# A change to a kernel

A Trainium2 kernel in raw Bass. Each change is traced through the code before it is run; then its result is given, and at the end why.

## The inputs

From the reference program:

~~~python
D_MODEL = 1024
BATCH = 1
SEQ = 1024
DEPTH = 1
CONV_DIM = D_MODEL
CONV_KERNEL = 31
POOL_DIM = D_MODEL
POOL_WINDOWS = (2, 4, 8, 16)
N_POOL_GROUPS = len(POOL_WINDOWS)
POOL_GROUP_DIM = POOL_DIM // N_POOL_GROUPS
POOL_OUT_GROUP_DIM = D_MODEL // N_POOL_GROUPS
D_FF = 2816
FFN_KERNEL = 3
IN_COLS = 2 * CONV_DIM + POOL_DIM + 2 * D_MODEL
EPS = 1e-6
kernel_name = "hybrid_gated_conformer_pool_block"
_drawn_inputs = setup_inputs
def setup_inputs(seed: int = 0) -> dict:
    key = jax.random.key(seed)
    ks = jax.random.split(key, 20)
    f32 = jnp.float32
    nrm = lambda k, shape: jax.random.normal(k, shape, f32)
    L, D = DEPTH, D_MODEL
    return {
        "x": nrm(ks[0], (BATCH, SEQ, D)),
        "w_in": nrm(ks[1], (L, D, IN_COLS)) * D ** -0.5,
        "b_in": nrm(ks[2], (L, IN_COLS)) * 0.02,
        "conv_dw_w": nrm(ks[3], (L, CONV_KERNEL, CONV_DIM)) * CONV_KERNEL ** -0.5,
        "conv_dw_b": nrm(ks[4], (L, CONV_DIM)) * 0.02,
        "conv_ln_g": 1.0 + 0.05 * nrm(ks[5], (L, CONV_DIM)),
        "conv_ln_b": 0.02 * nrm(ks[6], (L, CONV_DIM)),
        "conv_w_out": nrm(ks[7], (L, CONV_DIM, D)) * CONV_DIM ** -0.5,
        "pool_w": nrm(ks[8], (L, N_POOL_GROUPS, POOL_GROUP_DIM, POOL_OUT_GROUP_DIM)) * POOL_GROUP_DIM ** -0.5,
        "pool_scale": 1.0 + 0.05 * nrm(ks[9], (L, D)),
        "mix_w_out": nrm(ks[10], (L, D, D)) * D ** -0.5,
        "norm_mix": 1.0 + 0.05 * nrm(ks[11], (L, D)),
        "ffn_w_up": nrm(ks[12], (L, D, 2 * D_FF)) * D ** -0.5,
        "ffn_dw_w": nrm(ks[13], (L, FFN_KERNEL, 2 * D_FF)) * FFN_KERNEL ** -0.5,
        "ffn_dw_b": nrm(ks[14], (L, 2 * D_FF)) * 0.02,
        "ffn_w_down": nrm(ks[15], (L, D_FF, D)) * D_FF ** -0.5,
        "norm_ffn": 1.0 + 0.05 * nrm(ks[16], (L, D)),
        "norm_final": 1.0 + 0.05 * nrm(ks[17], (D,)),
    }
def setup_inputs(seed=0):
    import zlib
    import numpy as np
    out = dict(_drawn_inputs(seed))
    spreads = {}
    factors = {'b_in': 6.445,
     'conv_dw_b': 4.413,
     'conv_ln_g': 2.858,
     'conv_ln_b': 8.0,
     'ffn_dw_b': 4.066,
     'pool_scale': 3.492,
     'norm_ffn': 2.711}
    for name, (base, spread) in spreads.items():
        noise = np.random.default_rng([zlib.crc32(name.encode()), seed]).standard_normal(out[name].shape)
        drawn = base * np.exp(spread * noise) if base else spread * noise
        out[name] = __import__('jax').numpy.asarray(drawn.astype(out[name].dtype))
    for name, factor in factors.items():
        out[name] = (out[name] * factor).astype(out[name].dtype)
    return out
~~~

## The kernel

This version passes the check below. Parts that the changes do not touch are left out, as marked.

~~~python
EPS = 1e-6
P = 128
SEQ = 1024
HALF = SEQ // 2
DM = 1024
KT = DM // P
TAPS = 31
PAD = TAPS - 1
WINDOWS = (2, 4, 8, 16)
NG = len(WINDOWS)
WPAD = max(WINDOWS)
D_FF = 2816
FT = D_FF // P
CH = 8 * P
CHUNK_PAIRS = 2
STEPS = FT // CHUNK_PAIRS
_cols = {}
_n = 0
for _name, _w in (("norm_mix", KT), ("b_in", 5 * KT), ("conv_w", KT * TAPS), ("conv_b", KT), ("ln_g", KT),
                  ("ln_b", KT), ("scale", KT), ("norm_ffn", KT), ("norm_final", KT),
                  ("ffn_w", 2 * FT * 3), ("ffn_b", 2 * FT), ("edge", NG * WPAD)):
    _cols[_name] = _n
    _n += _w
NPAR = _n
START = tuple((x[0], int(x[1])) for x in (
# ... lines 26 to 28 left out
def in_order():
    return list(START) + [(k, c) for c in range(PAIR0, KT) for k in "ab"]
CHUNK, TURN = {}, {}
# ... lines 32 to 36 left out
N_PAIRS, T_PAIRS = CHUNK["a", PAIR0] - 2 * PAIR0, TURN["a", PAIR0] - 2 * PAIR0
N_OUT = 5 * KT
N_MIX = N_OUT + KT
N_FFN = N_MIX + KT
UPC = 2 * CHUNK_PAIRS
DNC = 2
NCHUNKS = N_FFN + STEPS * (UPC + DNC)
BESIDE = {2: ["glu0"], 4: ["w0", "w1"], 5: ["glu1"], 8: ["lo0", "cs0"], 9: ["glu2"], 12: ["lo1", "cs1", "w2"],
# ... lines 45 to 48 left out
def build(nc, xT, wstream, pool_w, params, outT):
# ... lines 50 to 53 left out
    ACT = mybir.ActivationFunctionType
    ALU = mybir.AluOpType
    MEAN_AT = 5
    LAST_SQUARES = 2
    ctx = ExitStack()
    with ctx:
        def sb(name, cols, dt=f32):
            return ctx.enter_context(nc.sbuf_tensor(name, [P, cols], dt))
        def two_views(name_f32, name_f32r, cols):
            with nc.sbuf_tensor(name_f32, [P, cols], f32) as plain:
                pass
            return plain, sb(name_f32r, cols, f32r)
        def sem(name):
            return ctx.enter_context(nc.semaphore(name))
        def sems(*names):
            return [sem(n) for n in names]
        TS = KT * SEQ
        h_hi, h_lo = sb("h_hi", TS, f32r), sb("h_lo", TS, f32r)
        res = sb("res", TS)
        cv, cv_r = two_views("cv", "cv_r", TS)
# ... lines 74 to 76 left out
        GLW = PAD + SEQ + 2
        tmp = sb("tmp", 2 * GLW + 2 * SEQ + WPAD)
        par = sb("par", NPAR)
        eps = sb("eps", 1)
        mean_w = sb("mean_w", P)
        ps = ctx.enter_context(nc.psum_tensor("ps", [P, 4 * SEQ], f32))
        def slot(n, a=0, b=SEQ):
            return ps[:, n * SEQ + a:n * SEQ + b]
        def bank(n, a=0, b=HALF):
            return ps[:, n * HALF + a:n * HALF + b]
        def tile(t, i, a=0, b=SEQ):
            return t[:, bass.ds(i * SEQ + a, b - a)]
        def span(h):
            return h * HALF, (h + 1) * HALF
        def par1(name, i):
            return par[:, bass.ds(i + _cols[name], 1)]
        csum = tmp[:, 2 * GLW:2 * GLW + SEQ]
        sgb = tmp[:, 2 * GLW + SEQ:2 * GLW + 2 * SEQ]
        def glu(c, a, n=SEQ):
            return tmp[:, bass.ds((c % 2) * GLW + a, n)]
        sq = [tmp[:, i * GLW:i * GLW + SEQ] for i in range(2)]
        acc_a = [tmp[:, i * SEQ:(i + 1) * SEQ] for i in range(2)]
        acc_b = [tmp[:, (2 + i) * SEQ:(3 + i) * SEQ] for i in range(2)]
        n2_rinv = [tmp[:, h * GLW + HALF:h * GLW + SEQ] for h in range(2)]
        nt = [tmp[:, 2 * GLW + i * HALF:2 * GLW + (i + 1) * HALF] for i in (0, 2, 3, 1)]
        n1_sq = [[t[:, i * HALF:(i + 1) * HALF] for i in range(KT)] for t in (tmp, cv)]
        n1_nt = [cv[:, (8 + i) * HALF:(9 + i) * HALF] for i in range(4)]
        n1_rinv = [cv[:, (12 + h) * HALF:(13 + h) * HALF] for h in range(2)]
        nf_sq = [tmp[:, i * HALF:(i + 1) * HALF] for i in range(2)]
        nf_sum = tmp[:, 2 * HALF:3 * HALF]
        nf_rinv = [tmp[:, (3 + h) * HALF:(4 + h) * HALF] for h in range(2)]
        XW = WPAD + SEQ
        px = [cv[:, 6 * SEQ:6 * SEQ + XW], ga[:, 6 * SEQ:6 * SEQ + XW]]
        pst = [tmp[:, 2 * GLW + SEQ:2 * GLW + SEQ + XW], res[:, 6 * SEQ:6 * SEQ + XW]]
# ... lines 111 to 113 left out
        GW = 4 * P
# ... lines 115 to 118 left out
        x_loaded = [[sem(f"x_loaded{h}{q}") for q in range(2)] for h in range(2)]
        raw_loaded = [sem(f"raw_loaded{s}") for s in range(2)]
        split_go, w_hi_done, w_split, w_used = sems("split_go", "w_hi_done", "w_split", "w_used")
        consts, act_go = sems("consts", "act_go")
        s1_half, s1_out, pool_mm = sems("s1_half", "s1_out", "pool_mm")
        n1 = [{n: sem(f"n1_{h}_{n}") for n in ("sq_a", "sq_v", "sum", "var", "std", "rinv", "val", "hi", "lo_v", "lo_p")} for h in range(2)]
        pads, sums, pw_hi_done, pw_lo_done, p_mean, p_hi, p_lo = sems(
            "pads", "sums", "pw_hi_done", "pw_lo_done", "p_mean", "p_hi", "p_lo")
        val_out, glu_done, conv_tap, conv_last, cv_done, cs_done, gb_done = sems(
            "val_out", "glu_done", "conv_tap", "conv_last", "cv_done", "cs_done", "gb_done")
        ln = {n: sem("ln_" + n) for n in ("mean", "d", "sq", "sum", "var", "std", "rinv", "n", "z")}
        z_hi, z_lo = sems("z_hi", "z_lo")
        co_a, co_m, co_hi, co_lo = sems("co_a", "co_m", "co_hi", "co_lo")
        x1_done, mix_half = sems("x1_done", "mix_half")
        n2_sq, n2_sum = sems("n2_sq", "n2_sum")
        n2 = [{n: sem(f"n2_{h}_{n}") for n in ("var", "std", "rinv", "val", "hi", "lo_v", "lo_p")} for h in range(2)]
        f_acca, f_accb, f_ca1, f_ca, f_cb1, f_cb, f_gelu, f_g, f_hi, f_lo, dn_mm, dn_ev = sems(
            "f_acca", "f_accb", "f_ca1", "f_ca", "f_cb1", "f_cb", "f_gelu", "f_g", "f_hi", "f_lo", "dn_mm", "dn_ev")
        x2_mm, x2_done, last_gain, last_out = sems("x2_mm", "x2_done", "last_gain", "last_out")
        nf = [{n: sem(f"nf_{h}_{n}") for n in ("sq", "sum", "var", "std", "rinv", "out")} for h in range(2)]
        block = ctx.enter_context(nc.Block())
        def wait(eng, s, v):
            if not (isinstance(v, int) and v <= 0):
                eng.wait_ge(s, v)
        def out_of(turn):
            return 2 * turn + 2
        @block.sync
        def _(sp):
            x_s, x_d = res[:, :].rearrange("p (k n) -> p k n", k=KT), xT.rearrange("(k p) n -> p k n", p=P)
            for h in range(2):
                for q in range(2):
                    k, (a, b) = slice(4 * q, 4 * q + 4), span(h)
                    sp.dma_start(x_s[:, k, a:b], x_d[:, k, a:b]).then_inc(x_loaded[h][q], 16)
                if h == 0:
                    sp.dma_start(par[:, 0:KT], params[:, 0:KT]).then_inc(gain_loaded, 16)
                    for s in range(2):
                        sp.dma_start(raw[:, s * CH:(s + 1) * CH], wstream[s * P:(s + 1) * P, :]).then_inc(raw_loaded[s], 16)
            sp.dma_start(par[:, KT:], params[:, KT:]).then_inc(par_loaded, 16)
            with sp.Fori(1, NCHUNKS // 2) as i:
                for s in range(2):
                    sp.wait_ge(w_split, 2 * i + s - 1)
                    sp.dma_start(raw[:, s * CH:(s + 1) * CH],
                                 wstream[bass.ds((2 * i + s) * P, P), :]).then_inc(raw_loaded[s], 16)
            o_d = outT.rearrange("(k p) n -> p k n", p=P)
            for h in range(2):
                for q in range(4):
                    k, (a, b) = slice(2 * q, 2 * q + 2), span(h)
                    if h and q == 3:
                        sp.wait_ge(last_out, 2)
                    else:
                        sp.wait_ge(nf[h]["out"], 2 * (q + 1))
                    sp.dma_start(o_d[:, k, a:b], x_s[:, k, a:b]).then_inc(out_stored, 16)
            sp.wait_ge(out_stored, 128)
        @block.gpsimd
        def _(pool):
            pool.memset(mean_w[:, :], 1.0 / DM).then_inc(consts, 1)
            pool.memset(eps[:, :], EPS).then_inc(consts, 1)
            def split(n, s, i):
                pool.wait_ge(raw_loaded[s], 16 * (i + 1))
                wait(pool, w_used, n - 1)
                pool.sem_inc(split_go, 1)
                r, hi, lo = (t[:, s * CH:(s + 1) * CH] for t in (raw, w_hi, w_lo))
                pool.tensor_scalar(hi, r, 1.0, 0.0, ALU.mult, ALU.add).then_inc(w_hi_done, 1)
                pool.wait_ge(w_hi_done, n + 1)
                pool.tensor_tensor(lo, r, hi.bitcast(f32), ALU.subtract).then_inc(w_split, 1)
            def beside(what, i):
                if what == "glu":
# ... lines 186 to 209 left out
            LOOSE = max(BESIDE) // 2 + 1
            for n in range(2):
                split(n, n, 0)
            def low_halves(z, h, bufs):
                for k in range(1, KT, 2):
                    pool.wait_ge(z["hi"], k + 1)
                    pool.tensor_tensor(tile(h_lo, k, *span(h)), bufs[k % 4], tile(h_hi, k, *span(h)).bitcast(f32),
                                       ALU.subtract).then_inc(z["lo_p"], 1)
# ... lines 218 to 222 left out
                pool.tensor_tensor(n1_sq[1][0], n1_sq[1][0], n1_sq[1][k], ALU.add).then_inc(n1[1]["sum"], 1)
# ... lines 224 to 228 left out
            def splits(i0, i1):
                with pool.Fori(i0, i1) as i:
                    for s in range(2):
                        split(2 * i + s, s, i)
            splits(LOOSE, N_FFN // 2 + 1)
            for h in range(2):
                low_halves(n2[h], h, nt)
            splits(N_FFN // 2 + 1, NCHUNKS // 2)
            for h in range(2):
                n = KT - LAST_SQUARES * h
                for m in range(1, n):
                    pool.wait_ge(nf[h]["sq"], m + 1)
                    if m > 1:
                        pool.wait_ge(nf[h]["sum"], m - 1)
                    elif h:
                        pool.wait_ge(nf[0]["var"], 1)
                    pool.tensor_tensor(nf_sum, nf_sq[0] if m == 1 else nf_sum, nf_sq[m % 2], ALU.add).then_inc(nf[h]["sum"], 1)
            pool.wait_ge(nf[1]["sq"], KT)
            last = [tile(res, k, *span(1)) for k in range(KT - 2, KT)]
            for j in range(2):
                pool.tensor_scalar(last[j], last[j], par1("norm_final", KT - 2 + j), None, ALU.mult).then_inc(last_gain, 1)
            pool.wait_ge(nf[1]["rinv"], 1)
            for j in range(2):
                pool.wait_ge(last_gain, j + 1)
                pool.tensor_tensor(last[j], last[j], nf_rinv[1], ALU.mult).then_inc(last_out, 1)
        @block.scalar
        def _(act):
            def deviation(z, dst, var, halves=1):
                act.wait_ge(z["var"], halves)
                act.activation(dst, var, ACT.Sqrt, bias=eps[:, :]).then_inc(z["std"], 1)
            def square1(h, k):
                act.wait_ge(x_loaded[h][k // 4], 16)
                act.activation(n1_sq[h][k], tile(res, k, *span(h)), ACT.Square).then_inc(n1[h]["sq_a"], 1)
            def high1(h, k):
                act.wait_ge(n1[h]["val"], k + 1)
                act.activation(tile(h_hi, k, *span(h)), n1_nt[k % 4], ACT.Copy).then_inc(n1[h]["hi"], 1)
            for k in range(0, KT, 2):
                square1(0, k)
            act.wait_ge(consts, 2)
            deviation(n1[0], n1_rinv[0], bank(4))
            for k in range(KT):
                high1(0, k)
                square1(1, k)
            deviation(n1[1], n1_rinv[1], bank(6))
            for k in range(KT):
                high1(1, k)
            def hold(i):
                if not isinstance(i, int):
                    act.sem_inc(act_go, 1)
            act.wait_ge(n1[1]["lo_v"], KT // 2)
            act.wait_ge(n1[1]["lo_p"], KT // 2)
            act.wait_ge(par_loaded, 16)
            act.dma_start(pw_raw, pool_w).then_inc(pw_loaded, 16)
# ... lines 282 to 292 left out
            def gate(c, turn, n):
                if c == 6:
                    act.wait_ge(p_lo, 2 * NG)
                read_out(turn, w_used, n + 1, tile(cv, c), ACT.Sigmoid, bias=par1("b_in", KT + c))
            def gate_a(c, turn, n):
                read_out(turn, w_used, n + 1, tile(ga, c), ACT.Sigmoid, bias=par1("b_in", 3 * KT + c))
            def gate_b(c, turn, n):
                wait(act, gb_done, c)
                if isinstance(c, int) and c == 0:
                    act.wait_ge(p_mean, 2 * NG)
                read_out(turn, w_used, n + 1, sgb, ACT.Sigmoid, bias=par1("b_in", 4 * KT + c))
            def pool_in(t, turn, n):
                wait(act, p_lo, 2 * (t // 2))
                read_out(turn, w_used, n + 1, px[t % 2][:, WPAD:], ACT.Identity, bias=par1("b_in", 2 * KT + t))
# ... lines 307 to 311 left out
            def pool_out(g, turn):
                for m in range(2):
                    read_out(turn + m, pool_mm, 2 * g + m + 1, tile(res, 2 * g + m), ACT.Copy, scale=par1("scale", 2 * g + m))
# ... lines 315 to 325 left out
            def gate_pair(c):
                gate_a(c, 2 * c + T_PAIRS, 2 * c + N_PAIRS)
                gate_b(c, 2 * c + T_PAIRS + 1, 2 * c + N_PAIRS + 1)
            with act.Fori(PAIR0, MEAN_AT) as c:
                gate_pair(c)
            def ln_squares(c0, c1):
                for c in range(c0, c1):
                    act.wait_ge(ln["d"], c + 1)
                    wait(act, ln["sum"], c - 1)
                    act.activation(sq[c % 2], tile(cv, c), ACT.Square).then_inc(ln["sq"], 1)
            ln_squares(0, 4)
            gate_a(MEAN_AT, 2 * MEAN_AT + T_PAIRS, 2 * MEAN_AT + N_PAIRS)
            ln_squares(4, KT)
            gate_b(MEAN_AT, 2 * MEAN_AT + T_PAIRS + 1, 2 * MEAN_AT + N_PAIRS + 1)
            deviation(ln, csum, slot(3), 2)
            def ln_silu(c0, c1):
                for c in range(c0, c1):
                    act.wait_ge(ln["n"], c + 1)
                    act.activation(tile(cv, c), tile(cv, c), ACT.Silu, bias=par1("ln_b", c), scale=par1("ln_g", c)).then_inc(ln["z"], 1)
            gate_a(MEAN_AT + 1, 2 * (MEAN_AT + 1) + T_PAIRS, 2 * (MEAN_AT + 1) + N_PAIRS)
            ln_silu(0, 3)
# ... lines 347 to 369 left out
            for k in range(KT - 1):
                act.wait_ge(x1_done, k + 1)
                wait(act, n2_sum, k - 1)
                act.activation(sq[k % 2], tile(res, k), ACT.Square).then_inc(n2_sq, 1)
            act.wait_ge(n2_sum, KT - 2)
            for h in range(2):
                act.wait_ge(x1_done, KT + h)
                act.activation(sq[(KT - 1) % 2][:, h * HALF:(h + 1) * HALF], tile(res, KT - 1, *span(h)),
                               ACT.Square).then_inc(n2_sq, 1)
            for h in range(2):
                deviation(n2[h], n2_rinv[h], slot(2, *span(h)))
            for h in range(2):
                for k in range(KT):
                    act.wait_ge(n2[h]["val"], k + 1)
                    act.activation(tile(h_hi, k, *span(h)), nt[k % 4], ACT.Copy).then_inc(n2[h]["hi"], 1)
            def up(p, s, gs, n, dn_need):
                act.wait_ge(w_used, n + 1)
                wait(act, f_g, p - 1)
                act.activation(acc_a[s], slot(2 * s), ACT.Identity, bias=par1("ffn_b", p), scale=par1("ffn_w", p * 3 + 2)).then_inc(f_acca, 1)
                act.wait_ge(f_ca, p + 1)
                act.activation(acc_a[s], acc_a[s], ACT.Gelu_apprx_tanh).then_inc(f_gelu, 1)
                act.wait_ge(w_used, n + 2)
                wait(act, f_lo, p - 1)
                act.activation(acc_b[s], slot(2 * s + 1), ACT.Identity, bias=par1("ffn_b", p + FT), scale=par1("ffn_w", (p + FT) * 3 + 2)).then_inc(f_accb, 1)
                act.wait_ge(f_g, p + 1)
                if dn_need is not None:
                    act.wait_ge(w_used, dn_need)
                act.activation(tile(cv_r, gs), acc_b[s], ACT.Copy).then_inc(f_hi, 1)
# ... lines 398 to 410 left out
            for h in range(2):
                z = nf[h]
                for m in range(KT):
                    act.wait_ge(x2_done, h * KT + m + 1)
                    if m >= 2:
                        act.wait_ge(z["sum"], max(m - 2, 1))
                    elif h:
                        act.wait_ge(nf[0]["sum"], KT - 1)
                    act.activation(nf_sq[m % 2], tile(res, m, *span(h)), ACT.Square).then_inc(z["sq"], 1)
                    if h and m == 2:
                        deviation(nf[0], nf_rinv[0], bank(6))
            deviation(nf[1], nf_rinv[1], bank(7))
        @block.vector
        def _(dve):
            def invert(z, dst):
                dve.wait_ge(z["std"], 1)
                dve.reciprocal(dst, dst).then_inc(z["rinv"], 1)
            def normed(z, h, gain, rinv, bufs, fourth=None):
                dve.wait_ge(z["rinv"], 1)
                shared = z is not n1[0]
                lows = [0]
                def low(k):
                    if shared and k % 2:
                        return
                    dve.wait_ge(z["hi"], k + 1)
                    dve.tensor_tensor(tile(h_lo, k, *span(h)), bufs[k % 4], tile(h_hi, k, *span(h)).bitcast(f32),
                                      ALU.subtract).then_inc(z["lo_v"], 1)
                    lows[0] += 1
                for k in range(KT):
                    if k == 3 and fourth:
                        dve.wait_ge(*fourth)
                    if k >= 4:
                        if shared and k % 2:
                            dve.wait_ge(z["lo_p"], k // 2 - 1)
                        else:
                            dve.wait_ge(z["lo_v"], k // 2 - 1 if shared else k - 3)
                    dve.scalar_tensor_tensor(out=bufs[k % 4], in0=tile(res, k, *span(h)), scalar=par1(gain, k),
                                             in1=rinv, op0=ALU.mult, op1=ALU.mult).then_inc(z["val"], 1)
                    if k:
                        low(k - 1)
                low(KT - 1)
                dve.wait_ge(z["lo_v"], lows[0])
                if shared:
                    dve.wait_ge(z["lo_p"], KT // 2)
            for k in range(1, KT, 2):
                dve.wait_ge(x_loaded[0][k // 4], 16)
                dve.tensor_tensor(n1_sq[0][k], tile(res, k, *span(0)), tile(res, k, *span(0)), ALU.mult).then_inc(n1[0]["sq_v"], 1)
            dve.wait_ge(gain_loaded, 16)
            for h in range(2):
                invert(n1[h], n1_rinv[h])
                normed(n1[h], h, "norm_mix", n1_rinv[h], n1_nt)
            dve.wait_ge(par_loaded, 16)
            for c in range(2):
                dve.memset(glu(c, 0, PAD), 0.0).then_inc(pads, 1)
            dve.memset(csum, 0.0).then_inc(pads, 1)
            for t in px + pst:
                dve.memset(t[:, 0:WPAD], 0.0).then_inc(pads, 1)
# ... lines 468 to 517 left out
            def centre(c):
                dve.tensor_tensor(tile(cv, c), tile(cv, c), slot(2), ALU.subtract).then_inc(ln["d"], 1)
            def add_square(squared, summed, k):
                dve.wait_ge(squared, k + 1)
                wait(dve, summed, k)
                if k == 0:
                    dve.tensor_copy(csum, sq[0]).then_inc(summed, 1)
                else:
                    dve.tensor_tensor(csum, csum, sq[k % 2], ALU.add).then_inc(summed, 1)
            for c in range(KT):
                centre(c)
                if c:
                    add_square(ln["sq"], ln["sum"], c - 1)
            add_square(ln["sq"], ln["sum"], KT - 1)
            invert(ln, csum)
            dve.wait_ge(ln["rinv"], 1)
            for c in range(KT):
                dve.tensor_tensor(tile(cv, c), tile(cv, c), csum, ALU.mult).then_inc(ln["n"], 1)
            for h in range(2):
                for c in range(KT):
                    dve.wait_ge(z_hi, h * KT + c + 1)
# ... lines 539 to 557 left out
            for h in range(2):
                dve.wait_ge(*((mix_half, 1) if h == 0 else (w_used, N_FFN)))
                dve.tensor_tensor(tile(res, KT - 1, *span(h)), slot((KT - 1) % 2, *span(h)), tile(res, KT - 1, *span(h)),
                                  ALU.add).then_inc(x1_done, 1)
                if h == 0:
                    add_square(n2_sq, n2_sum, KT - 2)
            for h in range(2):
                invert(n2[h], n2_rinv[h])
                normed(n2[h], h, "norm_ffn", n2_rinv[h], nt, (n2[1]["var"], 1))
            def up(p, s, gs):
                for f, acc, started, first_tap, done, n in ((p, acc_a[s], f_acca, f_ca1, f_ca, 2 * s),
                                                            (p + FT, acc_b[s], f_accb, f_cb1, f_cb, 2 * s + 1)):
                    dve.wait_ge(started, p + 1)
                    for d, s_done in ((1, first_tap), (2, done)):
                        dve.scalar_tensor_tensor(out=acc[:, d:], in0=slot(n, 0, SEQ - d), scalar=par1("ffn_w", f * 3 + 2 - d),
                                                 in1=acc[:, d:], op0=ALU.mult, op1=ALU.add).then_inc(s_done, 1)
                        if d == 1:
                            dve.wait_ge(s_done, p + 1)
                dve.wait_ge(f_gelu, p + 1)
                dve.wait_ge(f_cb, p + 1)
                dve.tensor_tensor(acc_b[s], acc_a[s], acc_b[s], ALU.mult).then_inc(f_g, 1)
                dve.wait_ge(f_hi, p + 1)
                dve.tensor_tensor(tile(ga_r, gs), acc_b[s], tile(cv_r, gs).bitcast(f32), ALU.subtract).then_inc(f_lo, 1)
# ... lines 581 to 602 left out
            def last_add(h, m):
                dve.wait_ge(x2_mm, h * KT + m + 1)
                t = tile(res, m, *span(h))
                dve.tensor_tensor(t, bank((h * KT + m) % 6), t, ALU.add).then_inc(x2_done, 1)
            def final(h, k):
                if k == 0:
                    dve.wait_ge(nf[h]["rinv"], 1)
                t = tile(res, k, *span(h))
                dve.scalar_tensor_tensor(out=t, in0=t, scalar=par1("norm_final", k), in1=nf_rinv[h],
                                         op0=ALU.mult, op1=ALU.mult).then_inc(nf[h]["out"], 1)
            for m in range(KT):
                last_add(0, m)
            for m in range(3):
                last_add(1, m)
            invert(nf[0], nf_rinv[0])
            for m in range(3, KT):
                last_add(1, m)
                final(0, m - 3)
            for k in range(KT - 3, KT):
                final(0, k)
            invert(nf[1], nf_rinv[1])
            for k in range(KT - 2):
                final(1, k)
        @block.tensor
        def _(pe):
# ... lines 628 to 645 left out
            def pair_half(n, dst, h, ready, half_sem=None, between=(), at=None):
                for k in range(KT):
                    if k == at:
                        between()
                    pe.wait_ge(*ready(k))
                    for j in range(2):
                        if h == 0 and k == 0:
                            pe.wait_ge(w_split, n + j + 1)
                        c = ((n + j) % 2) * CH + k * P
                        last = three(slot(dst + j, *span(h)), w_hi[:, c:c + P], w_lo[:, c:c + P],
                                     tile(h_hi, k, *span(h)), tile(h_lo, k, *span(h)), k == 0, k == KT - 1)
                        if k == KT - 1 and (h or (j and half_sem)):
                            last.then_inc(w_used if h else half_sem, 1)
            def mean_of(dst, srcs, done):
                for i, (waits, src) in enumerate(srcs):
                    for w in waits:
                        pe.wait_ge(*w)
                    last = nc.tensor.matmul(dst, mean_w[:, :], src, start=i == 0, stop=i == len(srcs) - 1)
                last.then_inc(done, 1)
            def low_of(z, shared):
                if not shared:
                    return lambda k: (z["lo_v"], k + 1)
                return lambda k: (z["lo_p"] if k % 2 else z["lo_v"], k // 2 + 1)
            pe.wait_ge(consts, 2)
            mean_of(bank(4), [([(n1[0]["sq_v" if k % 2 else "sq_a"], k // 2 + 1)], n1_sq[0][k]) for k in range(KT)], n1[0]["var"])
            def variance1():
                first, rest = KT - LAST_SQUARES - 1, range(KT - LAST_SQUARES, KT)
                mean_of(bank(6), [([(n1[1]["sq_a"], k + 1)], n1_sq[1][k]) for k in rest]
                        + [([(n1[1]["sum"], first)], n1_sq[1][0])], n1[1]["var"])
            pair_half(0, 0, 0, low_of(n1[0], False), s1_half, variance1, KT - 1)
            pair_half(0, 0, 1, low_of(n1[1], True), s1_half)
            def through_slot1(kind_n, s, turn):
                pe.wait_ge(w_split, kind_n + 1)
                for h in range(2):
                    wait(pe, s1_out, 2 * turn + h - 1)
                    last = half_tile(s, slot(1, *span(h)), h, h_hi, h_lo)
                    last.then_inc(w_used if h else s1_half, 1)
            def value(c, n, s):
                wait(pe, val_out, c)
                project(n, s, 0, h_hi, h_lo)
# ... lines 686 to 697 left out
            for kind, i in START[2:]:
# ... lines 699 to 702 left out
                else:
                    through_slot1(CHUNK[kind, i], CHUNK[kind, i] % 2, TURN[kind, i])
            def gate_pairs(c0, c1):
                with pe.Fori(c0, c1) as c:
                    for j in range(2):
                        through_slot1(2 * c + N_PAIRS + j, j, 2 * c + T_PAIRS + j)
            gate_pairs(PAIR0, MEAN_AT)
            for h in range(2):
                mean_of(slot(2, *span(h)), [([(cs_done, KT)], csum[:, h * HALF:(h + 1) * HALF])], ln["mean"])
            gate_pairs(MEAN_AT, MEAN_AT + 1)
            for h in range(2):
                mean_of(slot(3, *span(h)), [([(ln["sum"], KT)], csum[:, h * HALF:(h + 1) * HALF])], ln["var"])
            gate_pairs(MEAN_AT + 1, KT)
            def pairs(first_n, free, read_out, mov_hi, mov_lo, ready, last_half=None):
                def two(i):
                    for j in range(2):
                        if isinstance(i, int) and i == 0:
                            pe.wait_ge(*free[j])
                        else:
                            pe.wait_ge(read_out, 2 * i + j - 1)
                        project(first_n + 2 * i + j, j, j, mov_hi, mov_lo,
                                ready if isinstance(i, int) and i == 0 and j == 0 else None,
                                last_half if isinstance(i, int) and i and j else None)
                two(0)
                n = KT // 2 - (last_half is not None)
                with pe.Fori(1, n) as i:
                    two(i)
                if last_half is not None:
                    two(KT // 2 - 1)
            pairs(N_OUT, ((val_out, KT), (s1_out, out_of(TURN["b", KT - 1]))), co_a, h_hi, h_lo, lambda h, k: (z_lo, h * KT + k + 1))
            pairs(N_MIX, ((co_a, KT - 1), (co_a, KT)), x1_done, cv_r, ga_r, lambda h, k: (co_lo, k + 1), mix_half)
            for h in range(2):
                a, b = span(h)
                mean_of(slot(2, a, b), [([(n2_sum, KT - 1)], csum[:, a:b]), ([(n2_sq, KT + h)], sq[(KT - 1) % 2][:, a:b])],
                        n2[h]["var"])
            def up(p, s, n, dn):
                wait(pe, f_cb, p - 1)
                for j in range(2):
                    if dn is not None:
                        pe.wait_ge(dn_ev, dn + 2 * s + j)
                    project(n + j, j, 2 * s + j, h_hi, h_lo)
            def down(q, n, gs):
# ... lines 745 to 755 left out
            def down_half(out, m, h, gs):
                for k in range(2):
                    c = (m // 4) * CH + ((m % 4) * 2 + k) * P
                    last = three(out, w_hi[:, c:c + P], w_lo[:, c:c + P],
                                 tile(cv_r, gs + k, *span(h)), tile(ga_r, gs + k, *span(h)), k == 0, k == 1)
                return last
# ... lines 762 to 775 left out
            q, n = STEPS - 1, NCHUNKS - 2
            pe.wait_ge(f_lo, 2 * q + 2)
            pe.wait_ge(dn_ev, 8 * q)
            def variance(h):
                z = nf[h]
                n = KT - LAST_SQUARES * h
                mean_of(bank(6 + h), [([(z["sum"], n - 1)], nf_sum)] + [([(z["sq"], m + 1)], nf_sq[m % 2]) for m in range(n, KT)],
                        z["var"])
            for h in range(2):
                for m in range(KT):
                    t = h * KT + m
                    if m % 4 == 0:
                        pe.wait_ge(w_split, n + m // 4 + 1)
                    wait(pe, x2_done, t - 5)
                    down_half(bank(t % 6), m, h, 0).then_inc(x2_mm, 1)
                    if h and m == 2:
                        variance(0)
            variance(1)
def lay_out(np, x, w_in, b_in, conv_dw_w, conv_dw_b, conv_ln_g, conv_ln_b, conv_w_out, pool_w, pool_scale,
            mix_w_out, norm_mix, ffn_w_up, ffn_dw_w, ffn_dw_b, ffn_w_down, norm_ffn, norm_final):
    def block_tiles(w):
        k, n = w.shape
        return w.reshape(k // P, P, n // P, P).transpose(2, 1, 0, 3).reshape(n // P, P, k)
# ... lines 799 to 803 left out
    def ups(q):
        return [t for p in range(CHUNK_PAIRS * q, CHUNK_PAIRS * (q + 1)) for t in (up[p], up[p + FT])]
# ... lines 806 to 810 left out
    def per_channel(v):
        return v.reshape(-1, P).T
# ... lines 813 to 825 left out
def kernel(**inputs):
# ... lines 827 to 832 left out
    args = [nc.dram_tensor(f"in_{n}", arrays[n].shape, mybir.dt.float32, kind="ExternalInput").ap()
            for n in ("xT", "wstream", "pool_w", "params")]
    out = nc.dram_tensor("outT", (DM, SEQ), mybir.dt.float32, kind="ExternalOutput").ap()
# ... lines 836 to 839 left out
~~~

## The check

Each version is built for the chip and then run in the instruction-level simulator with its race detector on. The run must end, and the outputs must be finite and agree with the reference within bounds. A version can fail by a data race, a semaphore race, a deadlock, NaN or inf, wrong values, a read of memory that it has not written, or a refusal by the build. The simulator fills memory that was never written with NaN and refuses most reads of bytes that still belong to an earlier tile. The race detector takes semaphore waits and drains, with what follows from them, as order. Queue order serves between TensorE's matmuls and transposes, except in the row-tile case below; on another engine it does not order a compute instruction's write after an earlier compute instruction's read, whatever the distance. It also counts as data races, when nothing orders them, two engines on one PSUM bank and 32-partition quadrant, reads included; two matmuls from different row tiles of one tiling mode into one bank and quadrant; and two Pool instructions in which different Q7 cores both read or both write the same 16 partitions, the cores being counted from each operand's start partition. A wait on an engine's compute instruction covers its earlier compute instructions. Most reads of SBUF or PSUM bytes last written under another tensor's name are refused, padding included.

## Change 1, to the kernel above

~~~diff
--- before.py
+++ after.py
@@ -55,6 +55,7 @@
     ALU = mybir.AluOpType
     MEAN_AT = 5
     LAST_SQUARES = 2
+    FINAL_SQUARES = 1
     ctx = ExitStack()
     with ctx:
         def sb(name, cols, dt=f32):
@@ -77,7 +78,9 @@
         GLW = PAD + SEQ + 2
         tmp = sb("tmp", 2 * GLW + 2 * SEQ + WPAD)
         par = sb("par", NPAR)
+        ones, ident = sb("ones", P), sb("ident", P)
         eps = sb("eps", 1)
+        small = sb("small", 48)
         mean_w = sb("mean_w", P)
         ps = ctx.enter_context(nc.psum_tensor("ps", [P, 4 * SEQ], f32))
         def slot(n, a=0, b=SEQ):
@@ -97,14 +100,15 @@
         sq = [tmp[:, i * GLW:i * GLW + SEQ] for i in range(2)]
         acc_a = [tmp[:, i * SEQ:(i + 1) * SEQ] for i in range(2)]
         acc_b = [tmp[:, (2 + i) * SEQ:(3 + i) * SEQ] for i in range(2)]
-        n2_rinv = [tmp[:, h * GLW + HALF:h * GLW + SEQ] for h in range(2)]
-        nt = [tmp[:, 2 * GLW + i * HALF:2 * GLW + (i + 1) * HALF] for i in (0, 2, 3, 1)]
+        diag = tmp[:, 0:SEQ]
+        nt = [tmp[:, 2 * GLW + i * HALF:2 * GLW + (i + 1) * HALF] for i in range(4)]
         n1_sq = [[t[:, i * HALF:(i + 1) * HALF] for i in range(KT)] for t in (tmp, cv)]
         n1_nt = [cv[:, (8 + i) * HALF:(9 + i) * HALF] for i in range(4)]
-        n1_rinv = [cv[:, (12 + h) * HALF:(13 + h) * HALF] for h in range(2)]
+        n1_diag = [cv[:, (12 + h) * HALF:(13 + h) * HALF] for h in range(2)]
         nf_sq = [tmp[:, i * HALF:(i + 1) * HALF] for i in range(2)]
         nf_sum = tmp[:, 2 * HALF:3 * HALF]
-        nf_rinv = [tmp[:, (3 + h) * HALF:(4 + h) * HALF] for h in range(2)]
+        nf_diag = [tmp[:, (3 + h) * HALF:(4 + h) * HALF] for h in range(2)]
+        nf_scale = tmp[:, 5 * HALF:6 * HALF]
         XW = WPAD + SEQ
         px = [cv[:, 6 * SEQ:6 * SEQ + XW], ga[:, 6 * SEQ:6 * SEQ + XW]]
         pst = [tmp[:, 2 * GLW + SEQ:2 * GLW + SEQ + XW], res[:, 6 * SEQ:6 * SEQ + XW]]
@@ -121,21 +125,21 @@
         split_go, w_hi_done, w_split, w_used = sems("split_go", "w_hi_done", "w_split", "w_used")
         consts, act_go = sems("consts", "act_go")
         s1_half, s1_out, pool_mm = sems("s1_half", "s1_out", "pool_mm")
-        n1 = [{n: sem(f"n1_{h}_{n}") for n in ("sq_a", "sq_v", "sum", "var", "std", "rinv", "val", "hi", "lo_v", "lo_p")} for h in range(2)]
+        n1 = [{n: sem(f"n1_{h}_{n}") for n in ("sq_a", "sq_v", "sum", "var", "std", "rinv", "diag", "bc", "val", "hi", "lo_v", "lo_p")} for h in range(2)]
         pads, sums, pw_hi_done, pw_lo_done, p_mean, p_hi, p_lo = sems(
             "pads", "sums", "pw_hi_done", "pw_lo_done", "p_mean", "p_hi", "p_lo")
         val_out, glu_done, conv_tap, conv_last, cv_done, cs_done, gb_done = sems(
             "val_out", "glu_done", "conv_tap", "conv_last", "cv_done", "cs_done", "gb_done")
-        ln = {n: sem("ln_" + n) for n in ("mean", "d", "sq", "sum", "var", "std", "rinv", "n", "z")}
+        ln = {n: sem("ln_" + n) for n in ("mean", "d", "sq", "sum", "var", "std", "rinv", "diag", "bc", "n", "z")}
         z_hi, z_lo = sems("z_hi", "z_lo")
         co_a, co_m, co_hi, co_lo = sems("co_a", "co_m", "co_hi", "co_lo")
         x1_done, mix_half = sems("x1_done", "mix_half")
         n2_sq, n2_sum = sems("n2_sq", "n2_sum")
-        n2 = [{n: sem(f"n2_{h}_{n}") for n in ("var", "std", "rinv", "val", "hi", "lo_v", "lo_p")} for h in range(2)]
+        n2 = [{n: sem(f"n2_{h}_{n}") for n in ("var", "std", "rinv", "diag", "bc", "val", "hi", "lo_v", "lo_p")} for h in range(2)]
         f_acca, f_accb, f_ca1, f_ca, f_cb1, f_cb, f_gelu, f_g, f_hi, f_lo, dn_mm, dn_ev = sems(
             "f_acca", "f_accb", "f_ca1", "f_ca", "f_cb1", "f_cb", "f_gelu", "f_g", "f_hi", "f_lo", "dn_mm", "dn_ev")
-        x2_mm, x2_done, last_gain, last_out = sems("x2_mm", "x2_done", "last_gain", "last_out")
-        nf = [{n: sem(f"nf_{h}_{n}") for n in ("sq", "sum", "var", "std", "rinv", "out")} for h in range(2)]
+        x2_mm, x2_done, last_gain, last_scale, last_out = sems("x2_mm", "x2_done", "last_gain", "last_scale", "last_out")
+        nf = [{n: sem(f"nf_{h}_{n}") for n in ("sq", "sum", "var", "std", "rinv", "diag", "bc", "out")} for h in range(2)]
         block = ctx.enter_context(nc.Block())
         def wait(eng, s, v):
             if not (isinstance(v, int) and v <= 0):
@@ -173,6 +177,11 @@
         def _(pool):
             pool.memset(mean_w[:, :], 1.0 / DM).then_inc(consts, 1)
             pool.memset(eps[:, :], EPS).then_inc(consts, 1)
+            pool.memset(ones[:, :], 1.0).then_inc(consts, 1)
+            pool.memset(ident[:, :], 0.0).then_inc(consts, 1)
+            pool.wait_ge(consts, 4)
+            pool.affine_select(out=ident[:, :], in_=ident[:, :], compare_op=ALU.not_equal, fill=1.0,
+                               base=0, pattern=[[-1, P]], channel_multiplier=1).then_inc(consts, 1)
             def split(n, s, i):
                 pool.wait_ge(raw_loaded[s], 16 * (i + 1))
                 wait(pool, w_used, n - 1)
@@ -235,7 +244,7 @@
                 low_halves(n2[h], h, nt)
             splits(N_FFN // 2 + 1, NCHUNKS // 2)
             for h in range(2):
-                n = KT - LAST_SQUARES * h
+                n = KT - FINAL_SQUARES * h
                 for m in range(1, n):
                     pool.wait_ge(nf[h]["sq"], m + 1)
                     if m > 1:
@@ -247,15 +256,15 @@
             last = [tile(res, k, *span(1)) for k in range(KT - 2, KT)]
             for j in range(2):
                 pool.tensor_scalar(last[j], last[j], par1("norm_final", KT - 2 + j), None, ALU.mult).then_inc(last_gain, 1)
-            pool.wait_ge(nf[1]["rinv"], 1)
+            pool.wait_ge(last_scale, 1)
             for j in range(2):
                 pool.wait_ge(last_gain, j + 1)
-                pool.tensor_tensor(last[j], last[j], nf_rinv[1], ALU.mult).then_inc(last_out, 1)
+                pool.tensor_tensor(last[j], last[j], nf_scale, ALU.mult).then_inc(last_out, 1)
         @block.scalar
         def _(act):
-            def deviation(z, dst, var, halves=1):
-                act.wait_ge(z["var"], halves)
-                act.activation(dst, var, ACT.Sqrt, bias=eps[:, :]).then_inc(z["std"], 1)
+            def deviation(z, std, var, n=HALF // P):
+                act.wait_ge(z["var"], 1)
+                act.activation(small[:, std:std + n], var[:, 0:n], ACT.Sqrt, bias=eps[:, :]).then_inc(z["std"], 1)
             def square1(h, k):
                 act.wait_ge(x_loaded[h][k // 4], 16)
                 act.activation(n1_sq[h][k], tile(res, k, *span(h)), ACT.Square).then_inc(n1[h]["sq_a"], 1)
@@ -265,11 +274,11 @@
             for k in range(0, KT, 2):
                 square1(0, k)
             act.wait_ge(consts, 2)
-            deviation(n1[0], n1_rinv[0], bank(4))
+            deviation(n1[0], 0, bank(4))
             for k in range(KT):
                 high1(0, k)
                 square1(1, k)
-            deviation(n1[1], n1_rinv[1], bank(6))
+            deviation(n1[1], 8, bank(6))
             for k in range(KT):
                 high1(1, k)
             def hold(i):
@@ -337,7 +346,7 @@
             gate_a(MEAN_AT, 2 * MEAN_AT + T_PAIRS, 2 * MEAN_AT + N_PAIRS)
             ln_squares(4, KT)
             gate_b(MEAN_AT, 2 * MEAN_AT + T_PAIRS + 1, 2 * MEAN_AT + N_PAIRS + 1)
-            deviation(ln, csum, slot(3), 2)
+            deviation(ln, 16, slot(3), KT)
             def ln_silu(c0, c1):
                 for c in range(c0, c1):
                     act.wait_ge(ln["n"], c + 1)
@@ -377,7 +386,7 @@
                 act.activation(sq[(KT - 1) % 2][:, h * HALF:(h + 1) * HALF], tile(res, KT - 1, *span(h)),
                                ACT.Square).then_inc(n2_sq, 1)
             for h in range(2):
-                deviation(n2[h], n2_rinv[h], slot(2, *span(h)))
+                deviation(n2[h], 32 + 8 * h, slot(3, *span(h)))
             for h in range(2):
                 for k in range(KT):
                     act.wait_ge(n2[h]["val"], k + 1)
@@ -418,15 +427,21 @@
                         act.wait_ge(nf[0]["sum"], KT - 1)
                     act.activation(nf_sq[m % 2], tile(res, m, *span(h)), ACT.Square).then_inc(z["sq"], 1)
                     if h and m == 2:
-                        deviation(nf[0], nf_rinv[0], bank(6))
-            deviation(nf[1], nf_rinv[1], bank(7))
+                        deviation(nf[0], 0, bank(6))
+            deviation(nf[1], 8, bank(4))
+            act.wait_ge(nf[1]["bc"], 2)
+            act.activation(nf_scale, bank(0), ACT.Copy).then_inc(last_scale, 1)
         @block.vector
         def _(dve):
-            def invert(z, dst):
+            def invert(z, std, dst, n=HALF // P):
                 dve.wait_ge(z["std"], 1)
-                dve.reciprocal(dst, dst).then_inc(z["rinv"], 1)
-            def normed(z, h, gain, rinv, bufs, fourth=None):
+                dve.reciprocal(small[:, std + n:std + 2 * n], small[:, std:std + n]).then_inc(z["rinv"], 1)
                 dve.wait_ge(z["rinv"], 1)
+                for j in range(n):
+                    dve.tensor_scalar(dst[:, j * P:(j + 1) * P], ident[:, :], small[:, std + n + j:std + n + j + 1], None,
+                                      ALU.mult).then_inc(z["diag"], 1)
+            def normed(z, h, gain, rinv, bufs):
+                dve.wait_ge(z["bc"], 1)
                 shared = z is not n1[0]
                 lows = [0]
                 def low(k):
@@ -437,8 +452,6 @@
                                       ALU.subtract).then_inc(z["lo_v"], 1)
                     lows[0] += 1
                 for k in range(KT):
-                    if k == 3 and fourth:
-                        dve.wait_ge(*fourth)
                     if k >= 4:
                         if shared and k % 2:
                             dve.wait_ge(z["lo_p"], k // 2 - 1)
@@ -452,13 +465,26 @@
                 dve.wait_ge(z["lo_v"], lows[0])
                 if shared:
                     dve.wait_ge(z["lo_p"], KT // 2)
-            for k in range(1, KT, 2):
-                dve.wait_ge(x_loaded[0][k // 4], 16)
-                dve.tensor_tensor(n1_sq[0][k], tile(res, k, *span(0)), tile(res, k, *span(0)), ALU.mult).then_inc(n1[0]["sq_v"], 1)
+            dve.wait_ge(consts, 5)
+            for q in range(2):
+                for k in range(4 * q + 1, 4 * q + 4, 2):
+                    dve.wait_ge(x_loaded[0][q], 16)
+                    dve.tensor_tensor(n1_sq[0][k], tile(res, k, *span(0)), tile(res, k, *span(0)), ALU.mult).then_inc(n1[0]["sq_v"], 1)
+                a = 4 * q * HALF
+                for n in (2, 1):
+                    if n == 2:
+                        dve.wait_ge(n1[0]["sq_a"], 2 * q + 2)
+                        dve.wait_ge(n1[0]["sq_v"], 2 * q + 2)
+                    else:
+                        dve.wait_ge(n1[0]["sum"], 2 * q + 1)
+                    dve.tensor_tensor(tmp[:, a:a + n * HALF], tmp[:, a:a + n * HALF], tmp[:, a + n * HALF:a + 2 * n * HALF],
+                                      ALU.add).then_inc(n1[0]["sum"], 1)
+            dve.wait_ge(n1[0]["sum"], 4)
+            dve.tensor_tensor(n1_sq[0][0], n1_sq[0][0], n1_sq[0][4], ALU.add).then_inc(n1[0]["sum"], 1)
             dve.wait_ge(gain_loaded, 16)
             for h in range(2):
-                invert(n1[h], n1_rinv[h])
-                normed(n1[h], h, "norm_mix", n1_rinv[h], n1_nt)
+                invert(n1[h], 8 * h, n1_diag[h])
+                normed(n1[h], h, "norm_mix", bank(5 + 2 * h), n1_nt)
             dve.wait_ge(par_loaded, 16)
             for c in range(2):
                 dve.memset(glu(c, 0, PAD), 0.0).then_inc(pads, 1)
@@ -529,10 +555,10 @@
                 if c:
                     add_square(ln["sq"], ln["sum"], c - 1)
             add_square(ln["sq"], ln["sum"], KT - 1)
-            invert(ln, csum)
-            dve.wait_ge(ln["rinv"], 1)
+            invert(ln, 16, diag, KT)
+            dve.wait_ge(ln["bc"], 1)
             for c in range(KT):
-                dve.tensor_tensor(tile(cv, c), tile(cv, c), csum, ALU.mult).then_inc(ln["n"], 1)
+                dve.tensor_tensor(tile(cv, c), tile(cv, c), slot(2), ALU.mult).then_inc(ln["n"], 1)
             for h in range(2):
                 for c in range(KT):
                     dve.wait_ge(z_hi, h * KT + c + 1)
@@ -562,8 +588,9 @@
                 if h == 0:
                     add_square(n2_sq, n2_sum, KT - 2)
             for h in range(2):
-                invert(n2[h], n2_rinv[h])
-                normed(n2[h], h, "norm_ffn", n2_rinv[h], nt, (n2[1]["var"], 1))
+                invert(n2[h], 32 + 8 * h, diag[:, h * HALF:(h + 1) * HALF])
+            for h in range(2):
+                normed(n2[h], h, "norm_ffn", slot(2, *span(h)), nt)
             def up(p, s, gs):
                 for f, acc, started, first_tap, done, n in ((p, acc_a[s], f_acca, f_ca1, f_ca, 2 * s),
                                                             (p + FT, acc_b[s], f_accb, f_cb1, f_cb, 2 * s + 1)):
@@ -606,21 +633,21 @@
                 dve.tensor_tensor(t, bank((h * KT + m) % 6), t, ALU.add).then_inc(x2_done, 1)
             def final(h, k):
                 if k == 0:
-                    dve.wait_ge(nf[h]["rinv"], 1)
+                    dve.wait_ge(nf[h]["bc"], 1)
                 t = tile(res, k, *span(h))
-                dve.scalar_tensor_tensor(out=t, in0=t, scalar=par1("norm_final", k), in1=nf_rinv[h],
+                dve.scalar_tensor_tensor(out=t, in0=t, scalar=par1("norm_final", k), in1=bank(7 - 2 * h),
                                          op0=ALU.mult, op1=ALU.mult).then_inc(nf[h]["out"], 1)
             for m in range(KT):
                 last_add(0, m)
             for m in range(3):
                 last_add(1, m)
-            invert(nf[0], nf_rinv[0])
+            invert(nf[0], 0, nf_diag[0])
             for m in range(3, KT):
                 last_add(1, m)
                 final(0, m - 3)
             for k in range(KT - 3, KT):
                 final(0, k)
-            invert(nf[1], nf_rinv[1])
+            invert(nf[1], 8, nf_diag[1])
             for k in range(KT - 2):
                 final(1, k)
         @block.tensor
@@ -656,23 +683,35 @@
                                      tile(h_hi, k, *span(h)), tile(h_lo, k, *span(h)), k == 0, k == KT - 1)
                         if k == KT - 1 and (h or (j and half_sem)):
                             last.then_inc(w_used if h else half_sem, 1)
-            def mean_of(dst, srcs, done):
-                for i, (waits, src) in enumerate(srcs):
-                    for w in waits:
-                        pe.wait_ge(*w)
-                    last = nc.tensor.matmul(dst, mean_w[:, :], src, start=i == 0, stop=i == len(srcs) - 1)
+            def mean_of(dst, src, wait_for, done):
+                pe.wait_ge(*wait_for)
+                nc.tensor.matmul(dst, mean_w[:, :], src, start=True, stop=True).then_inc(done, 1)
+            def variance(dst, srcs, done, n=HALF // P):
+                for wait_for, _ in srcs:
+                    pe.wait_ge(*wait_for)
+                for j in range(n):
+                    for i, (_, src) in enumerate(srcs):
+                        last = nc.tensor.matmul(dst[:, j:j + 1], src[:, j * P:(j + 1) * P], mean_w[:, 0:1],
+                                                start=i == 0, stop=i == len(srcs) - 1)
                 last.then_inc(done, 1)
+            def broadcast(z, dst, src):
+                pe.wait_ge(z["diag"], src.shape[-1] // P)
+                for a in range(0, src.shape[-1], HALF):
+                    last = nc.tensor.matmul(dst[:, a:a + HALF], ones[:, :], src[:, a:a + HALF], start=True, stop=True)
+                last.then_inc(z["bc"], 1)
             def low_of(z, shared):
                 if not shared:
                     return lambda k: (z["lo_v"], k + 1)
                 return lambda k: (z["lo_p"] if k % 2 else z["lo_v"], k // 2 + 1)
-            pe.wait_ge(consts, 2)
-            mean_of(bank(4), [([(n1[0]["sq_v" if k % 2 else "sq_a"], k // 2 + 1)], n1_sq[0][k]) for k in range(KT)], n1[0]["var"])
+            pe.wait_ge(consts, 5)
+            variance(bank(4), [((n1[0]["sum"], 5), n1_sq[0][0])], n1[0]["var"])
+            broadcast(n1[0], bank(5), n1_diag[0])
             def variance1():
                 first, rest = KT - LAST_SQUARES - 1, range(KT - LAST_SQUARES, KT)
-                mean_of(bank(6), [([(n1[1]["sq_a"], k + 1)], n1_sq[1][k]) for k in rest]
-                        + [([(n1[1]["sum"], first)], n1_sq[1][0])], n1[1]["var"])
+                variance(bank(6), [((n1[1]["sq_a"], k + 1), n1_sq[1][k]) for k in rest]
+                         + [((n1[1]["sum"], first), n1_sq[1][0])], n1[1]["var"])
             pair_half(0, 0, 0, low_of(n1[0], False), s1_half, variance1, KT - 1)
+            broadcast(n1[1], bank(7), n1_diag[1])
             pair_half(0, 0, 1, low_of(n1[1], True), s1_half)
             def through_slot1(kind_n, s, turn):
                 pe.wait_ge(w_split, kind_n + 1)
@@ -708,11 +747,13 @@
                         through_slot1(2 * c + N_PAIRS + j, j, 2 * c + T_PAIRS + j)
             gate_pairs(PAIR0, MEAN_AT)
             for h in range(2):
-                mean_of(slot(2, *span(h)), [([(cs_done, KT)], csum[:, h * HALF:(h + 1) * HALF])], ln["mean"])
+                mean_of(slot(2, *span(h)), csum[:, h * HALF:(h + 1) * HALF], (cs_done, KT), ln["mean"])
             gate_pairs(MEAN_AT, MEAN_AT + 1)
-            for h in range(2):
-                mean_of(slot(3, *span(h)), [([(ln["sum"], KT)], csum[:, h * HALF:(h + 1) * HALF])], ln["var"])
-            gate_pairs(MEAN_AT + 1, KT)
+            variance(slot(3), [((ln["sum"], KT), csum)], ln["var"], KT)
+            through_slot1(2 * (MEAN_AT + 1) + N_PAIRS, 0, 2 * (MEAN_AT + 1) + T_PAIRS)
+            broadcast(ln, slot(2), diag)
+            through_slot1(2 * (MEAN_AT + 1) + N_PAIRS + 1, 1, 2 * (MEAN_AT + 1) + T_PAIRS + 1)
+            gate_pairs(MEAN_AT + 2, KT)
             def pairs(first_n, free, read_out, mov_hi, mov_lo, ready, last_half=None):
                 def two(i):
                     for j in range(2):
@@ -733,8 +774,10 @@
             pairs(N_MIX, ((co_a, KT - 1), (co_a, KT)), x1_done, cv_r, ga_r, lambda h, k: (co_lo, k + 1), mix_half)
             for h in range(2):
                 a, b = span(h)
-                mean_of(slot(2, a, b), [([(n2_sum, KT - 1)], csum[:, a:b]), ([(n2_sq, KT + h)], sq[(KT - 1) % 2][:, a:b])],
-                        n2[h]["var"])
+                variance(slot(3, a, b), [((n2_sum, KT - 1), csum[:, a:b]), ((n2_sq, KT + h), sq[(KT - 1) % 2][:, a:b])],
+                         n2[h]["var"])
+            for h in range(2):
+                broadcast(n2[h], slot(2, *span(h)), diag[:, h * HALF:(h + 1) * HALF])
             def up(p, s, n, dn):
                 wait(pe, f_cb, p - 1)
                 for j in range(2):
@@ -776,11 +819,10 @@
             q, n = STEPS - 1, NCHUNKS - 2
             pe.wait_ge(f_lo, 2 * q + 2)
             pe.wait_ge(dn_ev, 8 * q)
-            def variance(h):
+            def final_variance(h, dst):
                 z = nf[h]
-                n = KT - LAST_SQUARES * h
-                mean_of(bank(6 + h), [([(z["sum"], n - 1)], nf_sum)] + [([(z["sq"], m + 1)], nf_sq[m % 2]) for m in range(n, KT)],
-                        z["var"])
+                n = KT - FINAL_SQUARES * h
+                variance(dst, [((z["sum"], n - 1), nf_sum)] + [((z["sq"], m + 1), nf_sq[m % 2]) for m in range(n, KT)], z["var"])
             for h in range(2):
                 for m in range(KT):
                     t = h * KT + m
@@ -789,8 +831,13 @@
                     wait(pe, x2_done, t - 5)
                     down_half(bank(t % 6), m, h, 0).then_inc(x2_mm, 1)
                     if h and m == 2:
-                        variance(0)
-            variance(1)
+                        final_variance(0, bank(6))
+                    if h and m == 4:
+                        broadcast(nf[0], bank(7), nf_diag[0])
+            pe.wait_ge(x2_done, 2 * KT - 3)
+            final_variance(1, bank(4))
+            broadcast(nf[1], bank(5), nf_diag[1])
+            broadcast(nf[1], bank(0), nf_diag[1])
 def lay_out(np, x, w_in, b_in, conv_dw_w, conv_dw_b, conv_ln_g, conv_ln_b, conv_w_out, pool_w, pool_scale,
             mix_w_out, norm_mix, ffn_w_up, ffn_dw_w, ffn_dw_b, ffn_w_down, norm_ffn, norm_final):
     def block_tiles(w):
~~~

### Trace

1. Hunks in order.
- FINAL_SQUARES = 1. New SBUF `ones`, `ident` (128 columns each) and `small` (48).
- Views: `diag` = tmp[0:1024], `nt` reordered, n1_diag and nf_diag in place of the rinv rows, `nf_scale` = tmp[2560:3072].
- Semaphores: "diag" and "bc" per norm, and last_scale.
- Pool: two memsets and an affine_select on `consts`; the final sum count changes; last products read nf_scale.
- Scalar: `deviation` writes 4 or 8 columns of small; final copy from bank 0.
- Vector: reciprocal on columns, diagonals, a tree sum for n1[0], PSUM rows as in1.
- Tensor: `variance` with one-column outputs, `broadcast`, new placements in banks 4 to 7, then 5 and 0.

2. Space. Is there room? Five 32 KiB tensors are 163840 B, if ga is one of them. raw, w_hi and w_lo at 2*CH floats take 24576, tmp 4176*4 = 16704, par 584*4 = 2336, eps and mean_w 516. That is 207972. The growth is 304*4 = 1216, giving 209188 against about 212,800. The lines declaring ga and the weight buffers are left out, so the sum is an estimate; no overflow appears. Semaphores grow by 15 to roughly 130, below the 256 on the core, of which some are reserved.

3. Arithmetic. `matmul(dst[:, j:j+1], src[:, j*P:(j+1)*P], mean_w[:, 0:1])` computes src.T @ (1/1024), one mean per token on its partition. All operands are f32 and the output is 128 partitions by one fp32 column. `ident * small[...]` puts rinv[p] at (p,p), and ones.T @ diag gives rinv[m] on every partition. ident is zeroed, `wait_ge(consts, 4)` covers that, and p-j != 0 keeps 0 while the diagonal takes fill 1.0. The value is right.

4. Does `start` on column j damage column j-1? The Trainium skill's PSUM page says first_mm clears written bits, not data, over the bank. The inner loop over i finishes each column's group before j advances, so no open group loses its bits. Scalar reads only var[:,0:n], all written.

5. small columns: n1 0-7 and 8-15, ln 16-31, n2 32-39 and 40-47, nf reuses 0-15. Width 48 fits. Reuse at nf: the Vector reads of small[4:8] for n1 were followed by diag, the PE wait, bc and the Vector wait, so they are ordered before the later writes.

6. n1[0] tree. q=0: squares k=1,3; waits sq_a>=2 and sq_v>=2; tmp[0:1024] += tmp[1024:2048], sum 1; wait 1; tmp[0:512] += tmp[512:1024], sum 2. q=1: a=2048, waits 4 and 4, sum 3, wait 3, sum 4. Then wait 4, n1_sq[0][0] += [4], sum 5. PE waits sum 5. All eight tiles are counted once.

7. n1 banks. Variance uses bank 4, broadcast bank 5, pair_half h=0 banks 0 and 2, variance1 bank 6, broadcast bank 7, pair_half h=1 banks 1 and 3. Vector reads 5 and then 7; Scalar reads 4 and 6. No two engines share a bank unordered. Could `broadcast(n1[1], ...)` after pair_half(0) hang? It needs diag, std and var[1]; variance1 runs inside pair_half at k=7, before its wait for lo_v 8, and Vector reaches invert(n1[1]) without needing PE's later work. It closes. Later users of bank 7 follow PE's wait on lo_p 4, which implies val 8.

8. ln. `variance(slot(3), ..., KT)` increments var once, and deviation now waits 1. Eight columns use src[:, 0:1024]. diag covers sq[0]; its last read, the add at k=6, precedes sum 8, PE, Scalar std and Vector's write. broadcast waits diag 8, writes banks 4 and 5 after every centre read, and increments bc once; Vector waits 1. csum is no longer overwritten, and PE's read is complete by var.

9. Deadlock around chunk a6? PE order: variance, a6, broadcast, b6. Chunk a6 needs s1_out for b5, and Scalar's gate_b(5) stands before deviation. Scalar then does gate_a(6), whose w_used PE supplies before broadcast, and ln_silu needs bc, whose diag depends only on the earlier std. b6 needs gate_a(6), done before ln_silu. Then Fori(7, 8) takes one pair. Chunks 2*6+N_PAIRS+j with buffers 0 and 1 match the old loop.

10. n2. Variances use banks 6 and 7, broadcasts 4 and 5. n2_sum 7 and n2_sq 8, 9 are the producers' counts. Does nt[1], now the second half of csum, get overwritten while PE reads it for half 1? Both inverts stand before both normed calls; `dve.wait_ge(z["std"], 1)` for n2[1] implies var[1], so the removed `fourth` wait is replaced. nt[3] ends at 4160 of 4176. diag[0:512] is written after n2_sum 7, when sq[0] has been read; half 1's sq[1] begins at 1056, outside diag.

11. When does PE overwrite slot 2 while Vector still reads it? FFN up with s=1 writes slots 2 and 3. The first up's lines are left out; printed pair_half writes dst and waits on lo counts, and only two weight buffers exist, so slots 2 and 3 come after the first pair, whose second half needs all lo values and hence all val reads. No printed line opposes it.

12. Final part, half 0. PE at t=10 computes bank 6; at t=12 it waits diag 4 of nf[0]. Vector's invert follows last_add(1,2), which needs x2_mm 11. Scalar's deviation follows its square at m=2, which needs nf[1] sum 1; Pool gives that after nf[0] var. All sit before t=12. Vector's final(0,0) waits bc after last_add(1,3), x2_mm 12. Bank 7 is outside t%6. No cycle.

13. Half 1. Pool's n = 7, so sums reach 6, covering m=0..6; PE adds nf_sq[1] for m=7 at sq 8. Scalar's m=7 square waits sum 5, after nf_sq[1] was consumed at m=5. PE waits x2_done 13: t=10 (bank 4), 11 (bank 5), 12 (bank 0) are all evicted, exactly the three banks reused. t=13..15 occupy 1, 2, 3. Scalar reads 4, Vector reads 5 = 7-2, Scalar copies 0 at bc 2. The two bc increments come from one in-order engine.

14. nf_scale at 2560:3072 lies in acc_b[0]; its last users precede PE's f_lo wait, and Scalar's write follows bc 2. Pool waits last_scale. nf_diag[1] ends at 2560, no overlap. Output counts 6 and last_out 2 are kept.

15. Operand rules: each new Vector instruction has at most one PSUM tensor input, Pool touches only SBUF, and Scalar writes SBUF. `consts` waits of 2, 4 and 5 meet in-order Pool increments.

16. Weighing: no fault found. The riskiest new access is the PE write to banks 4, 5 and 0 near the end beside Vector's last adds, closed by `pe.wait_ge(x2_done, 2 * KT - 3)`. The remaining doubt is the unseen FFN start and the builder's treatment of one-column fp32 matmuls. The forecast is a pass.

Verdict before the run: it passes the check (chance of passing: 88 in 100).

### Result

The version passed the check.

## Why change 1 passed

A near version failed with a data race:

~~~text
PsumBankConflict: PSUM bank conflict (core 0): Activation READ(ps) and the earlier DVE READ(ps) both use PSUM bank 5, partitions 0-31, and nothing orders them: the earlier instruction is DVE instruction #722 and engine Activation is only synchronized with DVE instructions through #716.
[cut]
~~~

From that version to this one:

~~~diff
--- before.py
+++ after.py
@@ -430,6 +430,6 @@
                         deviation(nf[0], 0, bank(6))
             deviation(nf[1], 8, bank(4))
-            act.wait_ge(nf[1]["bc"], 1)
-            act.activation(nf_scale, bank(5), ACT.Copy).then_inc(last_scale, 1)
+            act.wait_ge(nf[1]["bc"], 2)
+            act.activation(nf_scale, bank(0), ACT.Copy).then_inc(last_scale, 1)
         @block.vector
         def _(dve):
@@ -835,7 +835,8 @@
                     if h and m == 4:
                         broadcast(nf[0], bank(7), nf_diag[0])
-            pe.wait_ge(x2_done, 2 * KT - 4)
+            pe.wait_ge(x2_done, 2 * KT - 3)
             final_variance(1, bank(4))
             broadcast(nf[1], bank(5), nf_diag[1])
+            broadcast(nf[1], bank(0), nf_diag[1])
 def lay_out(np, x, w_in, b_in, conv_dw_w, conv_dw_b, conv_ln_g, conv_ln_b, conv_w_out, pool_w, pool_scale,
             mix_w_out, norm_mix, ffn_w_up, ffn_dw_w, ffn_dw_b, ffn_w_down, norm_ffn, norm_final):
~~~

The easiest place to break is the end of half 1, where the scale row has two readers. Vector runs `final(1, k)` for k = 0 to 5 with `in1=bank(7 - 2 * h)`, which is bank 5. Scalar copies the same values to `nf_scale` for Pool, which cannot read PSUM. Both readers are released by `nf[1]["bc"]`, and nothing orders one against the other.

In the near version Scalar read `bank(5)` too. The message reports an Activation read and an earlier DVE read of bank 5, DVE #722, with Activation synchronized only through #716. The DVE read is likely one from `final(1, k)`. The deciding rule is in the checker's terms and the message, and the Trainium skill's PSUM page agrees: two engines on one bank and quadrant conflict, reads against reads included.

Here PE writes a second copy with `broadcast(nf[1], bank(0), nf_diag[1])`, and Scalar reads `bank(0)` after `act.wait_ge(nf[1]["bc"], 2)`. Vector stays on bank 5. The copy needs bank 0 free: it last held t = 12, and the add that evicts it is the thirteenth, so `pe.wait_ge(x2_done, 2 * KT - 3)` waits for 13. The near version's 12 covered only banks 4 and 5. Vector's later adds use banks 1, 2 and 3.

On a chip. No chip run of this version is shown, and a pass in the simulator leaves that open.

The trace in hindsight. The forecast was right. Step 13 decided it: it puts Scalar on bank 0, Vector on bank 5 and the wait at 13, and the recount agrees (t = 10, 11, 12 in banks 4, 5, 0). Step 16 named PE's writes beside Vector's last adds as the main risk; the near run broke instead between two readers, which step 13 had separated. Step 11 rested on left-out FFN lines, and step 2 on left-out declarations. The pass settles, for build and checker, the space estimate, the FFN start and the one-column matmuls.

To carry over. When a broadcast row stays in PSUM and a second engine must read it, check that the two readers are ordered or use different banks, and that the wait before the extra copy covers the last eviction of its bank.
